# A change to a kernel

A Trainium2 kernel in Tile for eight cores. Each change is traced through the code before it is run; then its result is given, and at the end why.

## The inputs

From the reference program:

~~~python
D_MODEL = 1024
BATCH = 1
SEQ = 1024
DEPTH = 1
N_META = 16
CHUNK = 128
PAD = CHUNK - N_META
RET_HEADS = 4
RET_QK_DIM = 128
RET_V_DIM = 256
SWA_Q_HEADS = 16
SWA_KV_HEADS = 4
SWA_GROUP = SWA_Q_HEADS // SWA_KV_HEADS
SWA_HEAD_DIM = 64
SWA_WINDOW = 128
D_FF = 4 * D_MODEL
EPS = 1e-6
RET_QK_W = RET_HEADS * RET_QK_DIM
RET_V_W = RET_HEADS * RET_V_DIM
SWA_Q_W = SWA_Q_HEADS * SWA_HEAD_DIM
SWA_KV_W = SWA_KV_HEADS * SWA_HEAD_DIM
IN_SPLITS = (RET_QK_W, RET_QK_W, RET_V_W, RET_V_W, SWA_Q_W, SWA_KV_W, SWA_KV_W, D_MODEL, D_MODEL)
D_IN = 2 * RET_QK_W + 2 * RET_V_W + SWA_Q_W + 2 * SWA_KV_W + 2 * D_MODEL
kernel_name = 'hybrid_retention_swa_block'
_drawn_inputs = setup_float32
def setup_float32(seed: int = 0) -> dict:
    key = jax.random.key(0)
    ks = jax.random.split(key, 16)
    f = jnp.float32
    nrm = lambda k, shape, scale: jax.random.normal(k, shape, f) * scale
    return {
        'x': nrm(ks[0], (BATCH, SEQ, D_MODEL), 1.0),
        'meta_tokens': nrm(ks[1], (N_META, D_MODEL), 1.0),
        'mix_norm_g': 1.0 + nrm(ks[2], (DEPTH, D_MODEL), 0.02),
        'w_in': nrm(ks[3], (DEPTH, D_MODEL, D_IN), D_MODEL ** -0.5),
        'ret_norm_g': 1.0 + nrm(ks[4], (DEPTH, RET_HEADS, RET_V_DIM), 0.02),
        'q_norm_g': 1.0 + nrm(ks[5], (DEPTH, SWA_HEAD_DIM), 0.02),
        'k_norm_g': 1.0 + nrm(ks[6], (DEPTH, SWA_HEAD_DIM), 0.02),
        'sinks': nrm(ks[7], (DEPTH, SWA_Q_HEADS), 0.5),
        'w_ret_branch': nrm(ks[8], (DEPTH, RET_V_W, D_MODEL), RET_V_W ** -0.5),
        'w_swa_branch': nrm(ks[9], (DEPTH, SWA_Q_W, D_MODEL), SWA_Q_W ** -0.5),
        'w_out': nrm(ks[10], (DEPTH, D_MODEL, D_MODEL), D_MODEL ** -0.5),
        'mlp_norm_g': 1.0 + nrm(ks[11], (DEPTH, D_MODEL), 0.02),
        'w_up': nrm(ks[12], (DEPTH, D_MODEL, D_FF), D_MODEL ** -0.5),
        'w_down': nrm(ks[13], (DEPTH, D_FF, D_MODEL), D_FF ** -0.5),
    }
def setup_float32(seed=0):
    import zlib
    import numpy as np
    out = dict(_drawn_inputs(seed))
    spreads = {}
    factors = {'mix_norm_g': 3.69,
     'ret_norm_g': 8.0,
     'q_norm_g': 8.0,
     'k_norm_g': 8.0,
     'sinks': 8.0,
     'mlp_norm_g': 3.228}
    for name, (base, spread) in spreads.items():
        noise = np.random.default_rng([zlib.crc32(name.encode()), seed]).standard_normal(out[name].shape)
        drawn = base * np.exp(spread * noise) if base else spread * noise
        out[name] = __import__('jax').numpy.asarray(drawn.astype(out[name].dtype))
    for name, factor in factors.items():
        out[name] = (out[name] * factor).astype(out[name].dtype)
    return out
def setup_inputs():
    return {k: jnp.asarray(v).astype(jnp.bfloat16) for k, v in setup_float32(0).items()}
~~~

## The kernel

This version passes the check below. Parts that the changes do not touch are left out, as marked.

~~~python
import numpy as np
import ml_dtypes
import concourse.bass as bass
from concourse import mybir
F32 = mybir.dt.float32
BF = mybir.dt.bfloat16
ACTF = mybir.ActivationFunctionType
ALU = mybir.AluOpType
AX = mybir.AxisListType
D = 1024
EPS = 1e-6
RING = 12
GROUPS = [list(range(8))]
T0 = 504
C_VDEC, C_ODEC, C_FLAG, C_NSLOPE, C_HALO, C_MB = 0, 5, 9, 10, 14, 16
NC_TAB = C_MB + 256
def input_shard_spec():
    return {}
def _tables():
    tab = np.zeros((8, 128, NC_TAB), np.float64)
    i = np.arange(128)
    for c in range(8):
        p, j = c // 2, c % 2
        lg = np.log1p(-(2.0 ** (-5.0 - p)))
        for b in range(4):
            t = j * 512 + b * 128 + i
            tab[c, :, C_VDEC + b] = np.exp(-lg * (t - T0)) * 128.0**-0.5
            tab[c, :, C_ODEC + b] = 256 * EPS * np.exp(-2 * lg * (t - T0))
        if j == 0:
            tab[c, :16, C_VDEC + 4] = np.exp(-lg * (i[:16] - 16 - T0)) * 128.0**-0.5
        tab[c, :, C_FLAG] = j
        slopes = 2.0 ** (-8.0 * np.arange(1, 17) / 16)
        tab[c, :, C_NSLOPE : C_NSLOPE + 4] = -slopes[p * 4 : p * 4 + 4][None]
        tab[c, :, C_HALO] = -1e30 if j == 0 else 0.0
        mb = tab[c, :, C_MB:].reshape(128, 4, 4, 16)
# ... lines 36 to 50 left out
    return tab.astype(np.float32), dm.astype(np.float32), cb.astype(bf)
def kernel(tc, ins, outs):
# ... lines 53 to 66 left out
    with (
        tc.sbuf_pool(name="const", bufs=1) as cp,
        tc.sbuf_pool(name="work", bufs=2) as wp,
        tc.psum_pool(name="mm", bufs=3) as pm,
        tc.psum_pool(name="qk", bufs=2) as pq,
        tc.psum_pool(name="tr", bufs=2) as pt,
        tc.psum_pool(name="st", bufs=1) as ps,
    ):
# ... lines 75 to 77 left out
        def ring(nm):
            return wp.tile([128, 8, 512], BF, name=nm, tag="ring", bufs=RING)
        cb = cp.tile([128, 258], BF, name="cb")
        nc.sync.dma_start(out=cb[:], in_=cb_d[:, :])
        ident = cb[:, 0:128]
# ... lines 83 to 85 left out
        xt = [cp.tile([16 if t == 5 else 128, D], BF, name=f"xt{t}", tag=f"x{t}") for t in range(7)]
        def ldx(t, row):
            nc.sync.dma_start(out=xt[t][:], in_=x[bass.ds(row, 128), :])
# ... lines 89 to 91 left out
        nc.scalar.dma_start(out=xt[5][:], in_=meta[:, :])
# ... lines 93 to 99 left out
        wq = ring("wq")
        nc.sync.dma_start(out=wq[:, :, 128:384], in_=w_in[:, :, bass.ds(sp4 * 256 + 3072, 256)])
        nc.sync.dma_start(out=wq[:, :, 0:128], in_=w_in[:, :, bass.ds(sp4 * 128, 128)])
        wrg = ring("wrg")
        nc.sync.dma_start(out=wrg[:, :, 0:256], in_=w_in[:, :, bass.ds(sp4 * 256 + 2048, 256)])
        wgt = ring("wgt")
        for n in range(2):
            nc.sync.dma_start(
                out=wgt[:, :, n * 256 : n * 256 + 256], in_=w_in[:, :, bass.ds(sp4 * 256 + 4608 + n * 1024, 256)]
            )
        gpid = nc.gpsimd.partition_id()
        gp4 = gpid // 2
        tab = cp.tile([128, NC_TAB], F32, name="tab")
        nc.gpsimd.dma_start(out=tab[:], in_=tab_d[bass.ds(gpid, 1), :, :].rearrange("o p c -> p (o c)"))
        negh = cp.tile([128, 4], F32, name="negh")
        nc.gpsimd.memset(negh[:], -0.5)
        dist = cp.tile([128, 256], F32, name="dist")
        nc.gpsimd.dma_start(out=dist[:], in_=dm_d[:, :])
        sink_b = cp.tile([128, 4], BF, name="sink_b")
        nc.gpsimd.dma_start(out=sink_b[:], in_=ins["sinks"][0:1, bass.ds(gp4 * 4, 4)].to_broadcast([128, 4]))
        vec2 = cp.tile([12, 128], BF, name="vec2")
        nc.gpsimd.dma_start(out=vec2[0:8, :], in_=ins["mlp_norm_g"][0].rearrange("(k p) -> k p", p=128))
        nc.gpsimd.dma_start(out=vec2[8:10, :], in_=ins["ret_norm_g"][0, bass.ds(gp4, 1), :].rearrange("o (k p) -> (o k) p", p=128))
        for r, nm in ((10, "q_norm_g"), (11, "k_norm_g")):
            nc.gpsimd.dma_start(
                out=vec2[r : r + 1, :].rearrange("a (h d) -> a h d", h=2),
                in_=ins[nm][0:1, :].unsqueeze(1).to_broadcast([1, 2, 64]),
            )
        nc.gpsimd.dma_start(out=xt[6][0:64, :], in_=x[bass.ds(gpid * 64, 64), :])
        nc.gpsimd.dma_start(out=xt[6][64:128, :], in_=x[bass.ds(gpid * 64 + 512, 64), :])
        bulk = []
        def wpiece(nm, src):
            w = ring(nm)
            d = nc.sync.dma_start(out=w[:], in_=src)
            if len(bulk) >= 2:
                tc.add_manual_dep(
                    d.ins,
                    bulk[-2].ins.name,
                    mybir.DependencyInfo(mybir.DependencyClass.Sync, mybir.DependencyReason.DATA),
                    reason="bulk loads stay two deep",
                )
            bulk.append(d)
            return w
        half = lambda w, n: w[:, :, n * 512 : n * 512 + 512]
        wb = [[wpiece(f"w{b}{n}", half(w, n)) for n in range(2)] for b, w in (("r", w_r), ("s", w_s))]
        wo = [wpiece(f"wo{n}", half(w_o, n)) for n in range(2)]
        wu = [wpiece(f"wu{n}", half(w_u, n)) for n in range(8)]
        wd = [wpiece(f"wd{n}", w_d[:, (n % 4) * 8 : (n % 4) * 8 + 8, (n // 4) * 512 : (n // 4) * 512 + 512]) for n in range(8)]
        kT = cp.tile([128, 2, 656], BF, name="kT")
        nc.vector.memset(kT[:], 0.0)
        vmeta = cp.tile([128, 4, 64], BF, name="vmeta")
        nc.vector.memset(vmeta[:], 0.0)
        onesf = cp.tile([128, 128], F32, name="onesf")
        nc.vector.memset(onesf[:], 1.0)
        onesb = cp.tile([128, 1], BF, name="onesb")
        nc.vector.memset(onesb[:], 1.0)
        gm = cp.tile([128, 8], F32, name="gm")
        gv = cp.tile([128, 12], F32, name="gv")
        g_mix, g_mlp, g_ret = gm[:], gv[:, 0:8], gv[:, 8:10]
        xg = cp.tile([128, 8, 656], BF, name="xg", tag="xgt")
        xoT = cp.tile([128, 8, 128], BF, name="xoT")
        F7 = lambda nm: cp.tile([128, 7], F32, name=nm)
        ss, mse, rs, rs2, vsc, e64, eo, rsh, rs8 = (
            F7(n) for n in ("ss", "mse", "rs", "rs2", "vsc", "e64", "eo", "rsh", "rs8")
        )
        rows = lambda t: slice(0, 16 if t == 5 else 128)
        toks = lambda t: slice(t * 128, t * 128 + (16 if t == 5 else 128))
        def vec_cols(dst, src, n):
            vec_ps = pt.tile([128, n], BF, name="tr", tag="tr")
            nc.tensor.transpose(vec_ps[:], src[:], ident[0:n, 0:n])
            nc.vector.tensor_copy(dst, vec_ps[:])
        def rms_pow(o, a, e, n):
            nc.gpsimd.tensor_scalar(o, a, e, None, ALU.add)
            nc.gpsimd.tensor_tensor(o, o, n, ALU.pow)
        def prep(t):
            p, n = rows(t), rows(t).stop
            tp = pt.tile([128, 8, 128], BF, name="tr", tag="tr")
            for k in range(8):
                nc.tensor.transpose(tp[:, k, 0:n], xt[t][:, k * 128 : k * 128 + 128], ident[p, p])
            if t == 6:
# ... lines 180 to 194 stand in the diff
                nc.vector.reciprocal(rs2[p, c], mse[p, c])
            nc.vector.tensor_scalar(e64[p, c], mse[p, c], 64 * EPS, None, ALU.mult)
            if t != 4:
                vt = 4 if t == 5 else t
                nc.vector.tensor_tensor(vsc[p, c], rs2[p, c], tab[p, C_VDEC + vt : C_VDEC + vt + 1], ALU.mult)
        ktok, vtil, vsw, kn = {}, {}, {}, {}
        ssk = F7("ssk")
        rkn = F7("rkn")
# ... lines 203 to 217 stand in the diff
                ktok[t] = cp.tile([p.stop, 128], BF, name=f"ktok{t}")
                nc.scalar.copy(ktok[t][:], kp[p, 0:128])
                vtil[t] = cp.tile([p.stop, 256], BF, name=f"vtil{t}")
                nc.vector.tensor_scalar(vtil[t][:], kp[p, 128:384], vsc[p, c], None, ALU.mult)
            rms_pow(rkn[p, c], ssk[p, c], e64[p, c], negh[p, 0:1])
        def kv2(t):
            p, c = rows(t), slice(t, t + 1)
            kp = kps[t]
            vsw[t] = cp.tile([p.stop, 64], BF, name=f"vsw{t}")
            nc.vector.tensor_scalar(vsw[t][:], kp[p, 448:512], rs[p, c], None, ALU.mult)
            kn[t] = cp.tile([p.stop, 2, 64], BF, name=f"kn{t}")
            nc.vector.tensor_scalar(
                kn[t][:], kp[p, 384:448].unsqueeze(1).to_broadcast([p.stop, 2, 64]), rkn[p, c], None, ALU.mult
            )
        def s_update(t, n):
            nc.tensor.matmul(s_ps[:], lhsT=ktok[t][:], rhs=vtil[t][:], start=n == 0, stop=True, skip_group_check=True)
            nc.scalar.copy(s_loc[n][:], s_ps[:])
        gqk = cp.tile([128, 1], F32, name="gqk")
        sink = cp.tile([128, 4], F32, name="sink")
        bias = cp.tile([128, 4, 3, 128], F32, name="bias", tag="bias")
        def scales():
            nc.vector.tensor_scalar(rsh[:, 0:4], rs[:, 0:4], 0.5, None, ALU.mult)
            nc.vector.tensor_scalar(rs8[:, 0:4], rs[:, 0:4], 8.0, None, ALU.mult)
            nc.vector.tensor_tensor(eo[:, 0:4], mse[:, 0:4], tab[:, C_ODEC : C_ODEC + 4], ALU.mult)
            nc.vector.scalar_tensor_tensor(gqk[:], gv[:, 10:11], 8.0, gv[:, 11:12], ALU.mult, ALU.mult)
            nc.vector.tensor_copy(sink[:], sink_b[:])
        def biases():
            for h in range(4):
                nc.vector.tensor_scalar(
                    bias[:, h, 1:3, :],
                    dist[:].rearrange("p (a c) -> p a c", a=2),
                    tab[:, C_NSLOPE + h : C_NSLOPE + h + 1],
                    None,
                    ALU.mult,
                )
            nc.vector.tensor_scalar(bias[:, :, 0, :], bias[:, :, 1, :], tab[:, C_HALO : C_HALO + 1], None, ALU.add)
        qn, sqT, qps, rqs = {}, {}, {}, {}
        def qs(b):
            qp = pq.tile([128, 256], F32, name="qk", tag="qk") if b < 2 else pm.tile([128, 256], F32, name="mm", tag="mm")
            qps[b] = qp
            for k in range(8):
                nc.tensor.matmul(
                    qp[:], lhsT=xg[:, k, toks(b)], rhs=wq[:, k, 128:384], start=k == 0, stop=k == 7
                )
            sqj = wp.tile([128, 256], F32, name="sqj", tag="sqj")
            nc.scalar.activation(sqj[:], qp[:], ACTF.Square)
            ssq = wp.tile([128, 4], F32, name="ssq", tag="ssq")
            nc.vector.reduce_sum(ssq[:], sqj[:].rearrange("p (h d) -> p h d", h=4), axis=AX.X)
            rq = wp.tile([128, 4], F32, name="rq", tag="rq")
            rms_pow(rq[:], ssq[:], e64[:, b : b + 1], negh[:])
            rqs[b] = rq
        def qnorm(b):
            qn[b] = wp.tile([128, 4, 64], BF, name="qn", tag="qn")
            nc.vector.tensor_tensor(
                qn[b][:],
                qps[b][:].rearrange("p (h d) -> p h d", h=4),
                rqs[b][:].unsqueeze(2).to_broadcast([128, 4, 64]),
                ALU.mult,
            )
        def qt(b):
            tp = pt.tile([128, 2, 128], BF, name="tr", tag="tr")
            for f in range(2):
                nc.tensor.transpose(tp[:, f, :], qn[b][:].rearrange("p h d -> p (h d)")[:, f * 128 : f * 128 + 128], ident)
            sqT[b] = cp.tile([128, 2, 128], BF, name=f"sqT{b}")
            nc.scalar.copy(sqT[b][:], tp[:])
        def ktr():
            ktp = pt.tile([128, 656], BF, name="tr", tag="tr")
            for n, t in enumerate((4, 0, 1, 2, 3, 5)):
                m = rows(t).stop
# ... lines 287 to 376 stand in the diff
        scT = cp.tile([128, 4, 128], BF, name="scT")
        sg, yr_ = {}, {}
        s_in = cp.tile([128, 256], BF, name="s_in")
# ... lines 380 to 390 stand in the diff
                nc.tensor.transpose(krp[:, b * 128 : b * 128 + 128], ktok[b][:], ident)
            nc.scalar.copy(rkT[:], krp[:])
        def rscore():
            scp = pm.tile([128, 4, 128], F32, name="mm", tag="mm")
            for b in range(4):
# ... lines 396 to 411 stand in the diff
            nc.tensor.matmul(op[:], lhsT=rqT[:, s], rhs=s_in[:], start=False, stop=True)
            junk = wp.tile([128, 256], BF, name="junko", tag="junko")
            c = slice(b, b + 1)
# ... lines 415 to 420 stand in the diff
            s = slice(b * 128, b * 128 + 128)
            yp = pt.tile([128, 2, 128], BF, name="tr", tag="tr")
            for f in range(2):
                nc.tensor.transpose(yp[:, f, :], yr_[b][:, f * 128 : f * 128 + 128], ident)
            for f in range(2):
                nc.scalar.mul(yr_send[:, f, s], yp[:, f, :], g_ret[:, f : f + 1])
        rsb = cp.tile([128, 512], F32, name="rsb", tag="x5")
        tg_send = [cp.tile([128, 2, 512], BF, name=f"tg_send{br}", tag=f"x{2 + br}") for br in range(2)]
        def rowscale():
            dg = cp.tile([128, 4, 128], F32, name="dg", tag="x4")
            nc.vector.tensor_tensor(
                dg[:],
                ident.unsqueeze(1).to_broadcast([128, 4, 128]),
                rsh[:, 0:4].unsqueeze(2).to_broadcast([128, 4, 128]),
                ALU.mult,
            )
            rb_ps = pm.tile([128, 4, 128], F32, name="mm", tag="mm")
# ... lines 438 to 451 stand in the diff
        sched.__enter__()
        s_all = cp.tile([128, 8, 256], BF, name="s_all")
        yr_recv = cp.tile([128, 2, 512], BF, name="yr_recv")
        yw_recv = cp.tile([128, 2, 512], BF, name="yw_recv")
        tg_recv = [cp.tile([128, 2, 512], BF, name=f"tg_recv{br}") for br in range(2)]
        with tc.collective(
            replica_groups=GROUPS,
            shared_outs=[s_all[:], yr_recv[:], yw_recv[:], tg_recv[0][:], tg_recv[1][:]],
            sems=5,
        ) as cc:
            def a2a(i, dst, src):
                inc = cc.remote_dma_broadcast_einops(
                    dst[:], src[:], remote_sem=cc.sems[i], rearrange="R p f (S t) -> S p f (R t)"
# ... lines 465 to 539 stand in the diff
                s_all[:, bass.ds((vpid // 2) * 2, 1), :].rearrange("p o f -> p (o f)"),
                tab[:, C_FLAG : C_FLAG + 1],
# ... lines 542 to 568 stand in the diff
            nc.gpsimd.tensor_tensor(xg2[:], xoT[:], g_mlp.unsqueeze(2).to_broadcast([128, 8, 128]), ALU.mult)
            hg2 = cp.tile([128, 8], F32, name="hg2")
            nc.vector.tensor_scalar(hg2[:], g_mlp, 0.5, None, ALU.mult)
            mg = cp.tile([128, 8, 128], BF, name="mg", tag="x4")
            mr = cp.tile([128, 8, 128], F32, name="mr", tag="s_all2")
            for br, recv in ((0, yr_recv), (1, yw_recv)):
                for g in range(4):
                    bp = pm.tile([128, 2, 128], F32, name="mm", tag="mm")
                    for m in range(2):
                        for kk in range(8):
                            pr_, f = kk // 2, kk % 2
                            c0 = (g % 2) * 256 + m * 128
                            nc.tensor.matmul(
                                bp[:, m, :],
                                lhsT=wb[br][g // 2][:, kk, c0 : c0 + 128],
                                rhs=recv[:, f, pr_ * 128 : pr_ * 128 + 128],
                                start=kk == 0,
                                stop=kk == 7,
                            )
                    s = slice(g * 2, g * 2 + 2)
                    tgv = tg_recv[br][:, :, g * 128 : g * 128 + 128]
                    if br == 0:
                        nc.vector.scalar_tensor_tensor(mr[:, s, :], tgv, 1.0, bp[:], ALU.add, ALU.mult)
                    else:
                        t2 = wp.tile([128, 2, 128], F32, name="t2", tag="t2")
                        nc.vector.scalar_tensor_tensor(t2[:], tgv, 1.0, bp[:], ALU.add, ALU.mult)
                        nc.vector.tensor_tensor(mg[:, s, :], t2[:], mr[:, s, :], ALU.add)
            h1T = cp.tile([128, 8, 128], BF, name="h1T", tag="x0")
            h1g = cp.tile([128, 8, 128], BF, name="h1g", tag="x1")
            for g in range(4):
                hp_ = pm.tile([128, 2, 128], F32, name="mm", tag="mm")
                for m in range(2):
                    c0 = (g % 2) * 256 + m * 128
                    for k in range(8):
                        nc.tensor.matmul(
                            hp_[:, m, :], lhsT=wo[g // 2][:, k, c0 : c0 + 128], rhs=mg[:, k, :], start=k == 0, stop=k == 7
                        )
                for m in range(2):
                    mm_ = g * 2 + m
                    nc.vector.scalar_tensor_tensor(
                        h1g[:, mm_, :], hp_[:, m, :], hg2[:, mm_ : mm_ + 1], xg2[:, mm_, :], ALU.mult, ALU.add
                    )
                nc.vector.scalar_tensor_tensor(
# ... lines 612 to 621 stand in the diff
                        lhsT=wu[q][:, k, m * 128 : m * 128 + 128],
                        rhs=h1g[:, k, :],
                        start=k == 0,
                        stop=k == 7,
                    )
# ... lines 627 to 645 stand in the diff
        with tc.collective(replica_groups=GROUPS, shared_outs=[fallA[:], fallB[:]], sems=3) as cc2:
            for i, (fall, c0, w) in enumerate(((fallA, 0, 512), (fallB, 512, 256), (fallB, 768, 256))):
                n, o = c0 // 512, c0 % 512
                dp = pm.tile([128, w], F32, name="mm", tag="mm")
                for k in range(32):
                    nc.tensor.matmul(
                        dp[:], lhsT=uT[:, k, :], rhs=wd[n * 4 + k // 8][:, k % 8, o : o + w], start=k == 0, stop=k == 31
                    )
                fin = cp.tile([128, w], BF, name=f"fin{i}")
                nc.vector.scalar_tensor_tensor(fin[:], dp[:], rm[:], h1[:, c0 : c0 + w], ALU.mult, ALU.add)
                inc = cc2.remote_dma_broadcast_einops(
                    fall[:, :, o : o + w], fin[:], remote_sem=cc2.sems[i], repeat="R p f -> S p R f"
                )
                cc2.wait_inc(cc2.sems[i], inc, acquire=[fall[:, :, o : o + w]])
                for jj in range(2):
                    (nc.sync if jj == 0 else nc.scalar).dma_start(
                        out=ov[jj, :, :, c0 : c0 + w], in_=fall[jj * 64 : jj * 64 + 64, :, o : o + w]
                    )
        sched.__exit__(None, None, None)
~~~

## The check

Each version is built for the chip and then run in the instruction-level simulator with its race detector on. The run must end, and the outputs must be finite and agree with the reference within bounds. A version can fail by a data race, a semaphore race, a deadlock, NaN or inf, wrong values, a read of memory that it has not written, or a refusal by the build. The simulator fills memory that was never written with NaN and refuses most reads of bytes that still belong to an earlier tile. Tile gives a tile its slot at its first write; tiles of one tag take their slots in the order in which the code first writes them, while other ready work may be reordered; a deadlock over slots is found when the kernel is built. The race detector takes semaphore waits and drains, with what follows from them, as order. Queue order serves between TensorE's matmuls and transposes, except in the row-tile case below; on another engine it does not order a compute instruction's write after an earlier compute instruction's read, whatever the distance. It also counts as data races, when nothing orders them, two engines on one PSUM bank and 32-partition quadrant, reads included; two matmuls from different row tiles of one tiling mode into one bank and quadrant; and two Pool instructions in which different Q7 cores both read or both write the same 16 partitions, the cores being counted from each operand's start partition. A wait on an engine's compute instruction covers its earlier compute instructions. Most reads of SBUF or PSUM bytes last written under another tensor's name are refused, padding included.

## Change 1, to the kernel above

~~~diff
--- before.py
+++ after.py
@@ -180,15 +180,15 @@
                 nc.scalar.copy(xoT[:], tp[:])
                 return
             nc.vector.tensor_tensor(
-                xg[:, 0:5, toks(t)], tp[:, 0:5, 0:n], g_mix[:, 0:5].unsqueeze(2).to_broadcast([128, 5, n]), ALU.mult
-            )
-            for k in range(5, 8):
-                nc.scalar.mul(xg[:, k, toks(t)], tp[:, k, 0:n], g_mix[:, k : k + 1])
-        def xsq(t):
+                xg[:, :, toks(t)], tp[:, :, 0:n], g_mix.unsqueeze(2).to_broadcast([128, 8, n]), ALU.mult
+            )
+        def xsqA(t):
+            p = rows(t)
+            junk = wp.tile([128, D], BF, name="junk", tag="z")
+            nc.scalar.activation(junk[p, :], xt[t][:], ACTF.Square, accum_out=ss[p, t : t + 1])
+        def xsqD(t):
             p = rows(t)
             c = slice(t, t + 1)
-            junk = wp.tile([128, D], BF, name="junk", tag="z")
-            nc.scalar.activation(junk[p, :], xt[t][:], ACTF.Square, accum_out=ss[p, c])
             nc.vector.tensor_scalar(mse[p, c], ss[p, c], 1.0 / D, EPS, ALU.mult, ALU.add)
             nc.gpsimd.tensor_tensor(rs[p, c], mse[p, c], negh[p, 0:1], ALU.pow)
             if t != 4:
@@ -203,15 +203,19 @@
         s_ps = ps.tile([128, 256], F32, name="s_ps", tag="st")
         s_loc = [cp.tile([128, 256], BF, name=f"s_loc{b}") for b in range(5)]
         kps = {}
-        def kv(t):
-            p, c = rows(t), slice(t, t + 1)
-            kp = pm.tile([128, 512], F32, name="mm", tag="mm")
-            kps[t] = kp
-            for lo, hi in ((384, 512),) if t == 4 else ((128, 384), (0, 128), (384, 512)):
+        def kvm(t, parts=((128, 384), (0, 128), (384, 512))):
+            p = rows(t)
+            if t not in kps:
+                kps[t] = pm.tile([128, 512], F32, name="mm", tag="mm")
+            kp = kps[t]
+            for lo, hi in parts:
                 for k in range(8):
                     nc.tensor.matmul(
                         kp[p, lo:hi], lhsT=xg[:, k, toks(t)], rhs=wkv[:, k, lo:hi], start=k == 0, stop=k == 7
                     )
+        def kve(t):
+            p, c = rows(t), slice(t, t + 1)
+            kp = kps[t]
             junk = wp.tile([128, 64], BF, name="junkk", tag="junkk")
             nc.scalar.activation(junk[p, :], kp[p, 384:448], ACTF.Square, accum_out=ssk[p, c])
             if t != 4:
@@ -287,90 +291,108 @@
                 nc.tensor.transpose(ktp[:, n * 128 : n * 128 + m], kn[t][:].rearrange("p a b -> p (a b)"), ident[0:m, 0:m])
             nc.vector.tensor_scalar(kT[0:64, 0, :], ktp[0:64, :], gqk[0:64, :], None, ALU.mult)
             nc.vector.tensor_scalar(kT[64:128, 1, :], ktp[64:128, :], gqk[64:128, :], None, ALU.mult)
-        sc_, pr_, den_, nm_, yw_ = {}, {}, {}, {}, {}
         yw_send = cp.tile([128, 2, 512], BF, name="yw_send", tag="x1")
+        smeta = cp.tile([128, 16, 16], F32, name="smeta")
+        negm0 = cp.tile([128, 16], F32, name="negm0")
+        W = [{} for _ in range(4)]
+        def metas():
+            smp = ps.tile([128, 16, 16], F32, name="smp", tag="st")
+            for b in range(4):
+                for h in range(4):
+                    nc.tensor.matmul(
+                        smp[:, b * 4 + h, :], lhsT=sqT[b][:, h // 2, :], rhs=kT[:, h % 2, 640:656], start=True, stop=True
+                    )
+            nc.vector.tensor_tensor(
+                smeta[:], smp[:], tab[:, C_MB : C_MB + 256].rearrange("p (a m) -> p a m", m=16), ALU.add
+            )
+            nc.vector.tensor_reduce(negm0[:], smeta[:], AX.X, ALU.max, negate=True)
         def QK(b):
-            smp = ps.tile([128, 4, 16], F32, name="smp", tag="st")
-            for h in range(4):
-                nc.tensor.matmul(
-                    smp[:, h, :], lhsT=sqT[b][:, h // 2, :], rhs=kT[:, h % 2, 640:656], start=True, stop=True
-                )
-            qks = []
+            w = W[b]
+            w["qk"] = []
             for hp in range(2):
                 qk = pq.tile([128, 2, 256], F32, name="qk", tag="qk")
-                qks.append(qk)
+                w["qk"].append(qk)
                 for hh in range(2):
                     nc.tensor.matmul(
                         qk[:, hh, :], lhsT=sqT[b][:, hp, :], rhs=kT[:, hh, b * 128 : b * 128 + 256], start=True, stop=True
                     )
-            sc = wp.tile([128, 4, 272], F32, name="sc", tag="sc")
-            m0 = wp.tile([128, 4], F32, name="m0", tag="m0")
-            mx = wp.tile([128, 4], F32, name="mx", tag="mx")
-            nm = wp.tile([128, 4], F32, name="nm", tag="nm")
-            es = wp.tile([128, 4], F32, name="es", tag="es")
-            nc.vector.tensor_tensor(
-                sc[:, :, 0:16],
-                smp[:],
-                tab[:, C_MB + b * 64 : C_MB + b * 64 + 64].rearrange("p (h m) -> p h m", h=4),
-                ALU.add,
-            )
-            nc.vector.reduce_max(m0[:], sc[:, :, 0:16], axis=AX.X)
-            nc.vector.tensor_tensor(m0[:], m0[:], sink[:], ALU.max)
-            for h in range(4):
+            w["sc"] = wp.tile([128, 4, 272], F32, name="sc", tag="sc")
+            for nm in ("mx", "nm", "es", "den"):
+                w[nm] = wp.tile([128, 4], F32, name=nm, tag=nm)
+            w["pr"] = wp.tile([128, 4, 272], BF, name="pr", tag="pr")
+        def meta_cols(b):
+            nc.gpsimd.tensor_copy(W[b]["sc"][:, :, 0:16], smeta[:, b * 4 : b * 4 + 4, :])
+        def scores(b, hp):
+            w = W[b]
+            for hh in range(2):
+                h = hp * 2 + hh
                 nc.vector.tensor_tensor_reduce(
-                    sc[:, h, 16:272].rearrange("p (a c) -> p a c", a=2),
-                    qks[h // 2][:, h % 2, :].rearrange("p (a c) -> p a c", a=2),
+                    w["sc"][:, h, 16:272].rearrange("p (a c) -> p a c", a=2),
+                    w["qk"][hp][:, hh, :].rearrange("p (a c) -> p a c", a=2),
                     bias[:, h, 0:3:2, :] if b == 0 else bias[:, h, 1:3, :],
                     1.0,
-                    m0[:, h : h + 1],
+                    sink[:, h : h + 1],
                     ALU.add,
                     ALU.max,
-                    mx[:, h : h + 1],
-                )
-            nc.vector.tensor_scalar(nm[:], mx[:], -1.0, None, ALU.mult)
-            nc.vector.tensor_tensor(es[:], sink[:], mx[:], ALU.subtract)
-            den = wp.tile([128, 4], F32, name="den", tag="den")
-            pr = wp.tile([128, 4, 272], BF, name="pr", tag="pr")
-            for h in range(4):
+                    w["mx"][:, h : h + 1],
+                )
+            c = slice(hp * 2, hp * 2 + 2)
+            nc.vector.scalar_tensor_tensor(
+                w["nm"][:, c], w["mx"][:, c], -1.0, negm0[:, b * 4 + hp * 2 : b * 4 + hp * 2 + 2], ALU.mult, ALU.min
+            )
+        def exps(b, hp):
+            w = W[b]
+            for h in (hp * 2, hp * 2 + 1):
                 nc.scalar.activation(
-                    pr[:, h, :], sc[:, h, :], ACTF.Exp, bias=nm[:, h : h + 1], accum_out=den[:, h : h + 1]
-                )
-            nc.scalar.activation(es[:], es[:], ACTF.Exp)
-            prm = wp.tile([128, 4, 32], BF, name="prm", tag="prm")
-            nc.gpsimd.tensor_copy(prm[:], pr[:, :, 0:32])
-            nc.gpsimd.tensor_tensor(den[:], den[:], es[:], ALU.add)
-            pr_[b] = (pr, prm, den)
-        pT_ = {}
+                    w["pr"][:, h, :], w["sc"][:, h, :], ACTF.Exp, bias=w["nm"][:, h : h + 1], accum_out=w["den"][:, h : h + 1]
+                )
+            if hp == 1:
+                nc.gpsimd.tensor_tensor(w["es"][:], sink[:], w["nm"][:], ALU.add)
+                nc.scalar.activation(w["es"][:], w["es"][:], ACTF.Exp)
+                w["prm"] = wp.tile([128, 4, 32], BF, name="prm", tag="prm")
+                nc.gpsimd.tensor_copy(w["prm"][:], w["pr"][:, :, 0:32])
+                nc.gpsimd.tensor_tensor(w["den"][:], w["den"][:], w["es"][:], ALU.add)
         def PT(b):
-            pr, prm, den = pr_[b]
-            pp = pt.tile([128, 4, 2, 128], BF, name="tr", tag="tr")
+            w = W[b]
+            w["pp"] = pt.tile([128, 4, 2, 128], BF, name="tr", tag="tr")
             for h in range(4):
                 for kk in range(2):
-                    nc.tensor.transpose(pp[:, h, kk, :], pr[:, h, 16 + kk * 128 : 144 + kk * 128], ident)
-            pmt = pt.tile([128, 128], BF, name="tr", tag="tr")
-            nc.tensor.transpose(pmt[:], prm[:].rearrange("p h m -> p (h m)"), ident)
-            pT = wp.tile([128, 4, 2, 128], BF, name="pT", tag="pT")
-            pmT = wp.tile([128, 128], BF, name="pmT", tag="pmT")
-            nc.vector.tensor_copy(pT[:], pp[:])
-            nc.scalar.copy(pmT[:], pmt[:])
-            nc.vector.reciprocal(den[:], den[:])
-            pT_[b] = (pT, pmT)
+                    nc.tensor.transpose(w["pp"][:, h, kk, :], w["pr"][:, h, 16 + kk * 128 : 144 + kk * 128], ident)
+            w["pmt"] = pt.tile([128, 128], BF, name="tr", tag="tr")
+            nc.tensor.transpose(w["pmt"][:], w["prm"][:].rearrange("p h m -> p (h m)"), ident)
+        def PTe(b):
+            w = W[b]
+            w["pT"] = wp.tile([128, 4, 2, 128], BF, name="pT", tag="pT")
+            w["pmT"] = wp.tile([128, 128], BF, name="pmT", tag="pmT")
+            nc.vector.tensor_copy(w["pT"][:], w["pp"][:])
+            nc.scalar.copy(w["pmT"][:], w["pmt"][:])
         def PV(b):
-            pT, pmT = pT_[b]
-            den = pr_[b][2]
+            w = W[b]
             yo = pm.tile([128, 4, 64], F32, name="mm", tag="mm")
+            w["yo"] = yo
+            for h in range(4):
+                nc.tensor.matmul(
+                    yo[:, h, :], lhsT=w["pT"][:, h, 0, :], rhs=vsw[4 if b == 0 else b - 1][:], start=h == 0, stop=False
+                )
+                nc.tensor.matmul(yo[:, h, :], lhsT=w["pT"][:, h, 1, :], rhs=vsw[b][:], start=False, stop=False)
             nc.tensor.matmul(
-                yo[:].rearrange("p h d -> p (h d)"), lhsT=pmT[:], rhs=vmeta[:].rearrange("p h d -> p (h d)"), start=True, stop=False
-            )
-            for h in range(4):
-                nc.tensor.matmul(yo[:, h, :], lhsT=pT[:, h, 0, :], rhs=vsw[4 if b == 0 else b - 1][:], start=False, stop=False)
-                nc.tensor.matmul(yo[:, h, :], lhsT=pT[:, h, 1, :], rhs=vsw[b][:], start=False, stop=h == 3)
-            yw_[b] = wp.tile([128, 4, 64], BF, name="yw", tag="yw")
-            nc.vector.tensor_tensor(yw_[b][:], yo[:], den[:].unsqueeze(2).to_broadcast([128, 4, 64]), ALU.mult)
+                yo[:].rearrange("p h d -> p (h d)"),
+                lhsT=w["pmT"][:],
+                rhs=vmeta[:].rearrange("p h d -> p (h d)"),
+                start=False,
+                stop=True,
+            )
+        def PVe(b):
+            w = W[b]
+            nc.vector.reciprocal(w["den"][:], w["den"][:])
+            w["yw"] = wp.tile([128, 4, 64], BF, name="yw", tag="yw")
+            nc.vector.tensor_tensor(w["yw"][:], w["yo"][:], w["den"][:].unsqueeze(2).to_broadcast([128, 4, 64]), ALU.mult)
         def YT(b):
             ywp = pt.tile([128, 2, 128], BF, name="tr", tag="tr")
             for f in range(2):
-                nc.tensor.transpose(ywp[:, f, :], yw_[b][:].rearrange("p h d -> p (h d)")[:, f * 128 : f * 128 + 128], ident)
+                nc.tensor.transpose(
+                    ywp[:, f, :], W[b]["yw"][:].rearrange("p h d -> p (h d)")[:, f * 128 : f * 128 + 128], ident
+                )
             nc.scalar.copy(yw_send[:, :, b * 128 : b * 128 + 128], ywp[:])
         rqT = cp.tile([128, 512], BF, name="rqT")
         rkT = cp.tile([128, 512], BF, name="rkT")
@@ -380,11 +402,14 @@
         sso = F7("sso")
         rso = F7("rso")
         yr_send = cp.tile([128, 2, 512], BF, name="yr_send", tag="x0")
-        def rq_proj():
-            qp = pm.tile([128, 512], F32, name="mm", tag="mm")
-            for k in range(8):
-                nc.tensor.matmul(qp[:], lhsT=wq[:, k, 0:128], rhs=xg[:, k, 0:512], start=k == 0, stop=k == 7)
-            nc.scalar.copy(rqT[:], qp[:])
+        rqp = []
+        def rq_proj(half):
+            if half == 0:
+                rqp.append(pm.tile([128, 512], F32, name="mm", tag="mm"))
+            for k in range(half * 4, half * 4 + 4):
+                nc.tensor.matmul(rqp[0][:], lhsT=wq[:, k, 0:128], rhs=xg[:, k, 0:512], start=k == 0, stop=k == 7)
+            if half == 1:
+                nc.scalar.copy(rqT[:], rqp[0][:])
         def rk_tr():
             krp = pt.tile([128, 512], BF, name="tr", tag="tr")
             for b in range(4):
@@ -396,16 +421,21 @@
                 s = slice(b * 128, b * 128 + 128)
                 nc.tensor.matmul(scp[:, b, :], lhsT=rkT[:, s], rhs=rqT[:, s], start=True, stop=True)
             nc.vector.tensor_tensor(scT[:], scp[:], cmask.unsqueeze(1).to_broadcast([128, 4, 128]), ALU.mult)
+        gps = {}
         def rg(b):
             gp = pm.tile([128, 256], F32, name="mm", tag="mm")
+            gps[b] = gp
             for k in range(8):
                 nc.tensor.matmul(gp[:], lhsT=xg[:, k, toks(b)], rhs=wrg[:, k, 0:256], start=k == 0, stop=k == 7)
+        def rge(b):
+            gp = gps[b]
             th = wp.tile([128, 256], BF, name="th", tag="th")
             nc.scalar.activation(th[:], gp[:], ACTF.Tanh, scale=rsh[:, b : b + 1])
             sg[b] = cp.tile([128, 256], BF, name=f"sg{b}")
             nc.vector.scalar_tensor_tensor(sg[b][:], th[:], 1.0, gp[:], ALU.add, ALU.mult)
         def ro(b):
             op = pm.tile([128, 256], F32, name="mm", tag="mm")
+            gps[b] = op
             s = slice(b * 128, b * 128 + 128)
             nc.tensor.matmul(op[:], lhsT=scT[:, b, :], rhs=vtil[b][:], start=True, stop=False)
             nc.tensor.matmul(op[:], lhsT=rqT[:, s], rhs=s_loc[b][:], start=False, stop=False)
@@ -415,6 +445,8 @@
             nc.scalar.activation(junk[:], op[:], ACTF.Square, accum_out=sso[:, c])
             rms_pow(rso[:, c], sso[:, c], eo[:, c], negh[:, 0:1])
             nc.gpsimd.tensor_tensor(rso[:, c], rso[:, c], rs8[:, c], ALU.mult)
+        def roe(b):
+            op, c = gps[b], slice(b, b + 1)
             yr_[b] = wp.tile([128, 256], BF, name="yr", tag="yr")
             nc.vector.scalar_tensor_tensor(yr_[b][:], op[:], rso[:, c], sg[b][:], ALU.mult, ALU.mult)
         def roT(b):
@@ -438,14 +470,17 @@
             for b in range(4):
                 nc.tensor.matmul(rb_ps[:, b, :], lhsT=onesf[:], rhs=dg[:, b, :], start=True, stop=True)
             nc.scalar.copy(rsb[:], rb_ps[:].rearrange("p a b -> p (a b)"))
-        def gate(m):
-            gp = pm.tile([128, 512], F32, name="mm", tag="mm")
-            for k in range(8):
+        def gate(m, half):
+            if half == 0:
+                gps["g", m] = pm.tile([128, 512], F32, name="mm", tag="mm")
+            gp = gps["g", m]
+            for k in range(half * 4, half * 4 + 4):
                 nc.tensor.matmul(
                     gp[:], lhsT=wgt[:, k, m * 128 : m * 128 + 128], rhs=xg[:, k, 0:512], start=k == 0, stop=k == 7
                 )
+        def gatee(m):
             z = wp.tile([128, 512], F32, name="z", tag="z")
-            nc.vector.tensor_tensor(z[:], gp[:], rsb[:], ALU.mult)
+            nc.vector.tensor_tensor(z[:], gps["g", m][:], rsb[:], ALU.mult)
             nc.scalar.activation(tg_send[m // 2][:, m % 2, :], z[:], ACTF.Tanh)
         ET = mybir.EngineType
         sched = tc.manual_schedule(engines={ET.PE, ET.DVE, ET.Activation, ET.Pool})
@@ -465,75 +500,110 @@
                 )
                 cc.wait_inc(cc.sems[i], inc, acquire=[dst[:]])
             vec_cols(gm[:], vec, 8)
+            xsqA(0)
             prep(0)
-            xsq(0)
+            xsqA(5)
             prep(5)
-            xsq(5)
-            kv(0)
+            xsqD(0)
+            kvm(0, ((128, 384), (0, 128)))
+            xsqA(1)
             prep(1)
+            xsqD(5)
+            kvm(0, ((384, 512),))
+            kve(0)
+            xsqA(2)
+            kvm(5)
+            xsqD(1)
+            kv2(0)
+            kve(5)
+            prep(2)
+            xsqD(2)
+            xsqA(3)
+            kvm(1)
             biases()
-            xsq(1)
-            kv(5)
-            kv2(0)
+            kve(1)
+            kv2(5)
             s_update(5, 0)
-            prep(2)
-            xsq(2)
-            kv(1)
-            kv2(5)
             s_update(0, 1)
             prep(3)
-            xsq(3)
-            kv(2)
+            xsqD(3)
+            xsqA(4)
+            kvm(2)
+            kve(2)
             kv2(1)
             s_update(1, 2)
             prep(4)
-            xsq(4)
-            kv(3)
+            xsqD(4)
+            kvm(3)
+            kve(3)
             kv2(2)
             s_update(2, 3)
             vec_cols(gv[:], vec2, 12)
-            kv(4)
+            kvm(4, ((384, 512),))
+            kve(4)
             kv2(3)
+            qs(0)
             s_update(3, 4)
+            kv2(4)
+            scales()
             for h in range(4):
                 nc.gpsimd.tensor_copy(vmeta[h * 32 : h * 32 + 16, h, :], vsw[5][:])
-            scales()
-            qs(0)
-            kv2(4)
             inc = cc.remote_dma_broadcast_einops(
                 s_all[:], s_loc[4][:], remote_sem=cc.sems[0], repeat="R p f -> S p R f"
             )
             cc.wait_inc(cc.sems[0], inc, acquire=[s_all[:]])
             qs(1)
-            qnorm(0)
             ktr()
             qs(2)
-            qnorm(1)
+            qnorm(0)
             qt(0)
             qs(3)
+            qnorm(1)
+            qt(1)
+            rq_proj(0)
+            QK(0)
             qnorm(2)
-            qt(1)
-            QK(0)
-            rq_proj()
+            qt(2)
+            scores(0, 0)
+            rq_proj(1)
             qnorm(3)
-            qt(2)
+            qt(3)
+            scores(0, 1)
+            metas()
+            meta_cols(0)
             rk_tr()
-            qt(3)
+            exps(0, 0)
+            rg(0)
+            exps(0, 1)
+            rge(0)
+            PT(0)
             QK(1)
+            meta_cols(1)
+            PTe(0)
+            scores(1, 0)
             rscore()
-            PT(0)
-            rg(0)
             PV(0)
+            exps(1, 0)
+            PVe(0)
+            scores(1, 1)
+            rg(1)
+            exps(1, 1)
+            rge(1)
+            YT(0)
+            rg(2)
+            PT(1)
             QK(2)
-            rg(1)
-            YT(0)
-            PT(1)
-            rg(2)
+            meta_cols(2)
+            PTe(1)
+            scores(2, 0)
             PV(1)
-            QK(3)
+            exps(2, 0)
+            PVe(1)
+            rge(2)
+            scores(2, 1)
             rg(3)
+            exps(2, 1)
             YT(1)
-            PT(2)
             vpid = nc.vector.partition_id()
             nc.vector.tensor_scalar(
                 s_in[:],
@@ -542,27 +612,51 @@
                 None,
                 ALU.mult,
             )
+            rge(3)
             ro(0)
+            PT(2)
+            QK(3)
+            meta_cols(3)
+            PTe(2)
+            scores(3, 0)
             ro(1)
             PV(2)
+            exps(3, 0)
+            roe(0)
+            PVe(2)
+            scores(3, 1)
             roT(0)
+            rowscale()
+            roe(1)
+            exps(3, 1)
+            roT(1)
+            YT(2)
             ro(2)
-            YT(2)
             PT(3)
-            roT(1)
+            PTe(3)
+            gate(0, 0)
+            roe(2)
+            PV(3)
+            PVe(3)
+            gate(0, 1)
+            YT(3)
+            a2a(2, yw_recv, yw_send)
             ro(3)
-            PV(3)
-            rowscale()
+            gatee(0)
             roT(2)
+            roe(3)
+            gate(1, 0)
             roT(3)
             a2a(1, yr_recv, yr_send)
-            YT(3)
-            a2a(2, yw_recv, yw_send)
-            gate(0)
-            gate(1)
+            gate(1, 1)
+            gatee(1)
             a2a(3, tg_recv[0], tg_send[0])
-            gate(2)
-            gate(3)
+            gate(2, 0)
+            gate(2, 1)
+            gatee(2)
+            gate(3, 0)
+            gate(3, 1)
+            gatee(3)
             a2a(4, tg_recv[1], tg_send[1])
             prep(6)
             xg2 = cp.tile([128, 8, 128], F32, name="xg2", tag="bias")
@@ -612,10 +706,12 @@
                     h1T[:, g * 2 : g * 2 + 2, :], hp_[:], 0.5, xoT[:, g * 2 : g * 2 + 2, :], ALU.mult, ALU.add
                 )
         uT = cp.tile([128, 32, 128], BF, name="uT", tag="xgt")
+        h2 = cp.tile([128, 8, 128], BF, name="h2", tag="x2")
+        rm = cp.tile([128, 1], F32, name="rm")
+        h1 = cp.tile([128, D], BF, name="h1", tag="x3")
         for q in range(8):
             up = pm.tile([128, 4, 128], F32, name="mm", tag="mm")
             for m in range(4):
-                ft = q * 4 + m
                 for k in range(8):
                     nc.tensor.matmul(
                         up[:, m, :],
@@ -627,19 +723,19 @@
             ur = wp.tile([128, 4, 128], BF, name="ur", tag="th")
             nc.scalar.activation(ur[:], up[:], ACTF.Relu)
             nc.vector.tensor_tensor(uT[:, q * 4 : q * 4 + 4, :], ur[:], ur[:], ALU.mult)
-        h2 = cp.tile([128, 8, 128], BF, name="h2", tag="x2")
-        nc.scalar.activation(h2[:], h1T[:], ACTF.Square)
-        ssp = pm.tile([128, 1], F32, name="mm", tag="mm")
-        for k in range(8):
-            nc.tensor.matmul(ssp[:], lhsT=h2[:, k, :], rhs=onesb[:], start=k == 0, stop=k == 7)
-        rm = cp.tile([128, 1], F32, name="rm")
-        nc.vector.tensor_scalar(rm[:], ssp[:], 1.0 / D, EPS, ALU.mult, ALU.add)
-        nc.vector.reciprocal(rm[:], rm[:])
-        htp = pt.tile([128, 8, 128], BF, name="tr", tag="tr")
-        for k in range(8):
-            nc.tensor.transpose(htp[:, k, :], h1T[:, k, :], ident)
-        h1 = cp.tile([128, D], BF, name="h1", tag="x3")
-        nc.scalar.copy(h1[:], htp[:].rearrange("p a b -> p (a b)"))
+            if q == 1:
+                nc.scalar.activation(h2[:], h1T[:], ACTF.Square)
+            if q == 3:
+                ssp = ps.tile([128, 1], F32, name="ssp", tag="st")
+                for k in range(8):
+                    nc.tensor.matmul(ssp[:], lhsT=h2[:, k, :], rhs=onesb[:], start=k == 0, stop=k == 7)
+                nc.vector.tensor_scalar(rm[:], ssp[:], 1.0 / D, EPS, ALU.mult, ALU.add)
+                nc.vector.reciprocal(rm[:], rm[:])
+            if q == 4:
+                htp = pt.tile([128, 8, 128], BF, name="tr", tag="tr")
+                for k in range(8):
+                    nc.tensor.transpose(htp[:, k, :], h1T[:, k, :], ident)
+                nc.scalar.copy(h1[:], htp[:].rearrange("p a b -> p (a b)"))
         ov = out[0].rearrange("(j r t) d -> j t r d", j=2, r=8)
         fallA = ring("fallA")
         fallB = ring("fallB")
~~~

### Trace

1. The hunks, in order.
 - `prep`: one DVE evacuation of `tp` (tag `tr`) into `xg`. `xsq` is split into `xsqA` (Act) and `xsqD` (DVE, Pool).
 - `kv` is split into `kvm` (PE, tag `mm`) and `kve`.
 - Attention is split: new tiles `smeta`, `negm0`; functions `metas` (bank `st`), `QK` (tag `qk`), `meta_cols`, `scores`, `exps`, `PT`/`PTe`, `PV`/`PVe`. `PV` starts its group differently.
 - `rq_proj` is halved, `rg`/`rge` and `ro`/`roe` are split, and `gps` holds their tiles.
 - `gate` is halved, with `gatee`.
 - The call list is reordered, `a2a(2)` and `a2a(1)` included.
 - In the tail, `h2`, `ssp` (now `st`), `rm`, `h1` move into the `q` loop.

2. `prep`: the evacuation takes all eight 128-column pieces with `g_mix.unsqueeze(2)` broadcast to `[128, 8, n]`. `tp` is 8*128*2 = 2048 bytes, one bank, the only PSUM input. VectorE reads any dtype from PSUM, and xg is in SBUF. Legal.

3. Does any `kve` run ahead of its statistics? `kve(0)` follows `xsqD(0)`, `kve(5)` follows `xsqD(5)`, `kve(1)` follows `xsqD(1)`, `kve(4)` follows `xsqD(4)`. Each `xsqD(t)` follows its `xsqA(t)`, which writes `ss[p, t : t + 1]`. `kvm(0, ...)` is issued in two calls, but `if t not in kps` keeps one tile, and each column group runs k = 0..7 unbroken before the next start clears bits. No open group is lost.

4. Can tag `mm` (3 slots) lock? First writes: kp0, kp5, kp1; kp2 needs kp0, last read in `kv2(0)`, listed earlier. kp3 needs kp5 (`kv2(5)` earlier), kp4 needs kp1 (`kv2(1)` earlier). qps2, qps3, rqp need kp2, kp3, kp4, all read by `kv2(4)`. In the middle, `rg(0)` needs qps2 (`qnorm(2)` earlier), scp needs qps3, `PV(0)` needs rqp. At the end, `ro(2)` needs `PV(2)`, read by `PVe(2)` earlier; `ro(3)` needs `ro(2)`, read by `roe(2)`; `gate(1,0)` needs `PV(3)`, read by `PVe(3)`; `gate(3,0)` needs `ro(3)`, read by `roe(3)`. No wait points forward.

5. Can `rq` (bufs 2) lock? `qs(2)` first writes the third `rq` on Pool while the first is read by `qnorm(0)`, listed after `qs(2)`. Pool waits for DVE there. DVE needs only `reduce_sum` of `ssq` 2, whose slot is free once Pool has run the first `rms_pow`, and then runs `qnorm(0)`, which needs `rq` 0 alone. `qs(3)` against `qnorm(1)` has the same shape. The engine waits form no cycle.

6. Tags `qk`, `tr`, `st`. `QK(1)` needs both tiles of `QK(0)`, read by `scores(0,0)` and `scores(0,1)` before it; `QK(3)` comes after `scores(2,1)`. `PT(b)` fills both `tr` slots, and only `QK` and `meta_cols` lie between it and `PTe(b)`. `smp` follows the last `s_update`, and `ssp` follows `smp`. Clean.

7. `PV`: does `start=h == 0` on 64 columns spoil the sum? The Trainium skill's page on PSUM states that the first matmul's flag clears the bits of the whole 2 KiB bank on the quadrants written, and later matmuls without it overwrite where the bit is clear. Thus h = 0 clears; h = 1, 2, 3 first write their own columns by overwriting, and the second matmul of each h adds. The closing `pmT` matmul covers all 256 columns, whose bits are set, and adds. Values are right.

8. Softmax algebra. `mx` is seeded with `sink`, and `nm = min(-mx, negm0)` with `negm0 = -max(smeta)`, so `nm` is minus the full maximum. `es = exp(sink + nm)` matches the old form. The table slice for (b, h) is `b * 4 + h`, agreeing with the old `C_MB + b * 64` plus 16h.

9. New names: who writes each before its first read? `sink` is written in `scales()`, before any `scores`. `smeta` is written in `metas()` and read by `meta_cols(0)` directly after. `negm0` is made by `negm0 = cp.tile([128, 16], F32, name="negm0")`; its only writer is `nc.vector.tensor_reduce(negm0[:], smeta[:], AX.X, ALU.max, negate=True)` inside `metas()`. No memset of it is printed, and the span 287 to 376 stands in full in the diff.
 Its reader is in `scores`:
 `w["nm"][:, c], w["mx"][:, c], -1.0, negm0[:, b * 4 + hp * 2 : b * 4 + hp * 2 + 2], ALU.mult, ALU.min`.
 The call order is `QK(0)`, `qnorm(2)`, `qt(2)`, `scores(0, 0)`, `rq_proj(1)`, `qnorm(3)`, `qt(3)`, `scores(0, 1)`, `metas()`, `meta_cols(0)`.

10. Could a dependency put `metas` first? `metas` needs `sqT[3]` from `qt(3)`, which is listed after `scores(0, 0)`. Reads are bound to writes already traced, and at `scores(0, 0)` `negm0` has none. The later write in `metas` can only become a write after that read. Reader and writer are both on DVE, inside the manual schedule that holds DVE to its order, so the read comes first on every schedule. It takes columns 0:2, and `scores(0, 1)` takes 2:4, both before the write. The tile has had no first write, so it has not even been given a slot. For b = 1, 2, 3 the reads come after `metas()`; only block 0 is hit. Followed on, `nm` would feed the bias of the Exp in `exps(0, 0)`, so any NaN appears downstream of the bad read.

11. Remaining places. `gps[b]` is overwritten by `ro(b)` only after `rge(b)`. `h2` is written after `h1T`; `h1` at q = 4 takes tag `x3` after the sends. Swapping `a2a(2)` with `a2a(1)` is the same on all cores, each with its own semaphore. Nothing else fails there.

12. Weighing: the `rq` wait and the `PV` start close. The read of `negm0` in `scores(0, 0)` and `scores(0, 1)` ahead of its only writer is certain on any schedule and precedes any output. The forecast is a refusal for reading memory that nothing has written.

Verdict before the run: it reads memory that it has not written, or goes out of bounds (chance of passing: 4 in 100).

### Result

The version read memory that it had not written, or went out of bounds.

~~~text
concourse.bass_interp.WorkerFailure: Worker process crashed during simulation: 2 (exit code 1), 6 (exit code 1)
Worker 2 raised RuntimeError: Attempt to read data for sbuf tensor negm0_239 (id: 75) accessed memory that's uninitialized
(The other workers' errors are in this exception's `raised`, and on stderr.)
~~~

## Trying a fix

Step 9 found this fault: the message's `negm0_239` (id 75) is that step's `negm0`, read by `scores(0, 0)` before `metas()` writes it. Workers 2 and 6 met it; the order is identical on all cores. `scores(0, 1)` has the same slip, so both calls must follow `metas()`.

~~~diff
--- before.py
+++ after.py
@@ -565,11 +565,11 @@
             qnorm(2)
             qt(2)
-            scores(0, 0)
             rq_proj(1)
             qnorm(3)
             qt(3)
-            scores(0, 1)
             metas()
             meta_cols(0)
+            scores(0, 0)
+            scores(0, 1)
             rk_tr()
             exps(0, 0)
~~~

All 16 columns of `negm0` are written before any `scores` reads them. `metas()` needs only `sqT`, `kT` and the `st` bank, none of which waits for `scores`. Both `qk` tiles stay held longer, but their next writer, `QK(1)`, still comes after both reads, so no slot wait points forward and no space is added. The remaining risk is a later fault that the early stop hid, for example in the new `PV` start or the tail. Chance of passing: 88 in 100.

The patched version passed the check.

The run confirms that with both `scores` calls moved, every written-memory, order and value check passes; it was not run on a chip. The patch cures the fault: it moves exactly the two early reads behind the write. Within `scores` only the closing `scalar_tensor_tensor` reads `negm0`; split off from it, block 0's reductions could have kept their place ahead of `metas()`. "needs only" omits `tab`, which `metas()` also reads. No other place needs mending.

## Why change 1 failed

The rule that decides, no read before a write, comes from the check. Before the change each block's `QK` formed its own `m0` ahead of its use. Without the refusal, leftover bytes would enter `nm`, the bias of block 0's Exp that stands for minus the maximum, so overflow or a vanished sum could follow. Which of the two early reads is reported is not named; likely `scores(0, 0)`, the first.

The trace in hindsight. The forecast was right. Steps 9 and 10 decided it, and both hold against the code: a single writer, and two block 0 reads listed earlier on the same engine. The `mm` reasoning of step 4 and the `PV` flags of step 7 concern lines that stand in the patched version too, which moves only the two block 0 `scores` calls; its pass supports them in the simulator. Step 11 gave little detail for the tail, though its lines are printed, and the same pass covers it there.

To carry over. When a per-block computation is replaced by one shared tile computed for all blocks, compare the position of its single producing call with the earliest call that reads it in the issue list.
